# Adaptively normalized block with gated pooling, attention and convolution branches

A Trainium2 kernel in raw Bass, and a series of changes to it. Each change is traced through the code, then its result is given.

The sync queue loads weight and modulation pieces into the `raw` buffers. For each weight piece the scalar engine rounds it into a `wh` slot and the vector engine subtracts to form `wl`, in a ring of four slots. The tensor engine multiplies each tile of a piece as three matmuls per token half, in the opening from `act_h`, `act_l`, `wh` and `wl`. In the opening, four quarters of seven chunks run interleaved: two chunks stay in PSUM accumulators, and five are computed, in the first three quarters, in three rotating banks, copied out by `keep` in the first quarter and summed by `add_part` in the next two. Semaphores such as `loaded`, `high_done`, `raw_done`, `used`, `part_copied` and `h_ready` order the engines.

## The inputs

The reference program's inputs, by name, type and shape:

~~~text
x: float32 [1, 256, 2048]
c: float32 [1, 2048]
norm_g: float32 [1, 2048]
w_ada: float32 [1, 2048, 6144]
b_ada: float32 [1, 6144]
w_in: float32 [1, 2048, 13824]
pool_w: float32 [1, 4, 256, 256]
pool_scale: float32 [1, 1024]
attn_sink: float32 [1, 16]
conv_dw: float32 [1, 31, 1024]
conv_dw_b: float32 [1, 1024]
conv_ln_g: float32 [1, 1024]
conv_ln_b: float32 [1, 1024]
conv_pw: float32 [1, 1024, 1024]
w_branch_pool: float32 [1, 1024, 2048]
w_branch_attn: float32 [1, 1024, 2048]
w_branch_conv: float32 [1, 1024, 2048]
w_out: float32 [1, 2048, 2048]
final_g: float32 [2048]
~~~

## The kernel

This version passes the check below. Parts that the changes do not touch are left out, as marked.

~~~python
import concourse.bass as bass
from concourse import mybir
from contextlib import ExitStack
P = 128
D_MODEL, SEQ = 2048, 256
TH = SEQ // P
KT = D_MODEL // P
COLS = 512
PK = 4
RING = 4
EPS = 1e-6
BRANCH = 1024
BT = BRANCH // P
TAPS = 31
HEADS, KV_HEADS, HEAD_DIM = 16, 4, 64
GROUP = HEADS // KV_HEADS
CHUNK = 64
WINDOWS = (2, 4, 8, 16)
PAD = 16
SLOT = TAPS - 1 + SEQ
COL_POOL_U, COL_POOL_Z, COL_Q, COL_KV, COL_ATTN_Z = 0, 1024, 2048, 3072, 3584
COL_CONV_A, COL_CONV_B, COL_CONV_Z, COL_GATES = 4608, 5632, 6656, 7680
MASKED = -1e30
V_NORM_G, V_B_ADA, V_POOL_SCALE, V_DW_B, V_LN_G, V_LN_B, V_ROWS = 0, 16, 48, 56, 64, 72, 80
CHUNKS = [("a0", 4), ("b0", 4), ("a1", 4), ("b1", 4), ("u0", 4), ("u1", 4), ("zp0", 4), ("zp1", 4),
# ... lines 26 to 30 left out
OPEN = ("a0", "b0", "a1", "b1", "u0", "u1", "zp0")
QUARTERS = 4
WIDTH = len(OPEN)
OPENING = WIDTH * QUARTERS
STAY = 2
NUM, CHUNK_OF, END = {}, {}, {}
_m, _n = 0, 0
for _name, _pieces in CHUNKS:
    for _i in range(_pieces):
        _at = _i * WIDTH + OPEN.index(_name) if _name in OPEN else _m + _i
        CHUNK_OF[_at] = (_name, _i, _pieces)
        END[_name] = _at + 1
# ... lines 43 to 46 left out
M_END = _m
LOADS = [(_kind, 0, _i) for _kind in ("scale", "shift") for _i in range(4)]
for _k in range(QUARTERS):
    for _j in range(WIDTH):
        LOADS += [("weights", WIDTH * _k + _j, 0)]
        if _k + 1 < QUARTERS and 2 <= _j < 6:
            LOADS += [("shift", _k + 1, _j - 2), ("scale", _k + 1, _j - 2)]
GATE_AFTER = (112, 113, 115, 116, 118, 119, 121, 122, 124, 125, 127, 128, 130, 131, 133, 134)
for _m in range(OPENING, M_END):
    LOADS += [("weights", _m, 0)]
    if _m in GATE_AFTER:
        LOADS += [("gate", *divmod(GATE_AFTER.index(_m), 4))]
LOAD_OF = {load: g for g, load in enumerate(LOADS)}
RAWS = 6
SLOT_OF, BEFORE = [], []
_last = {_s: -1 for _s in range(RAWS)}
for _g in range(len(LOADS)):
    _s = _g % RAWS if _g <= LOAD_OF["weights", WIDTH * (QUARTERS - 1), 0] else min(range(RING), key=_last.get)
    SLOT_OF.append(_s)
    BEFORE.append(_last[_s])
    _last[_s] = _g
def load_of(m):
    return LOAD_OF["weights", m, 0]
def by_heads(load):
    return load[0] == "weights" and CHUNK_OF[load[1]][0][:2] == "ba"
def landed(g):
    return sum((32 if by_heads(load) else 16) for s, load in zip(SLOT_OF[:g + 1], LOADS) if s == SLOT_OF[g])
def shifts(g):
    return sum(load[0] == "shift" for load in LOADS[:g + 1])
def raws(g):
    return g + 1 - shifts(g)
HALVED = (1, WIDTH - 2, WIDTH - 1, WIDTH)
TAPS_AT = {m: 4 for m in range(26, 88)}
QUAD = 32
def program(nc, a, out):
    F32 = mybir.dt.float32
    F32R = mybir.dt.float32r
    ALU = mybir.AluOpType
    ACT = mybir.ActivationFunctionType
    AX = mybir.AxisListType.X
    SHARE = 1280
    base = 16512
    KB = 1024
    def at(name, shape, dt, offset):
        return nc.alloc_sbuf_tensor_at(name, shape, dt, offset=base + offset)
    act_h = at("act_h", [P, KT, SEQ], F32R, 0)
    act_l = at("act_l", [P, KT, SEQ], F32R, 16 * KB)
    wh = at("wh", [P, RING, PK, COLS], F32R, 32 * KB)
    wl = at("wl", [P, RING, PK, COLS], F32R, 64 * KB)
    raw = [at(f"raw{s}", [P, PK, COLS], F32, offset * KB) for s, offset in enumerate((96, 104, 112, 120, 128, 184))]
    square_out = at("square_out", [P, D_MODEL], F32, 144 * KB)
    h_tmp = at("h_tmp", [P, PK, SEQ], F32, 136 * KB)
    x_chan = at("x_chan", [P, KT, SEQ], F32, 144 * KB)
    x_tok = at("x_tok", [P, TH, D_MODEL], F32, 160 * KB)
    ada_sums = at("ada_sums", [P, COLS], F32, 176 * KB)
    shift_rows = at("shift_rows", [P, COLS], F32, 178 * KB)
    c_wide = at("c_wide", [P, KT, QUAD], F32, 180 * KB)
    part = {name: at(f"part_{name}", [P, TH, COLS], F32, offset * KB)
            for name, offset in (("a1", 192), ("b1", 196), ("u0", 160), ("u1", 164), ("zp0", 140))}
    vec_rows = at("vec_rows", [P, P], F32, 192 * KB)
    tap_rows = at("tap_rows", [P, BRANCH], F32, 193 * KB)
# ... lines 108 to 171 left out
    with ctx:
        def bank(name, shape):
            return ctx.enter_context(nc.psum_tensor(name, shape, F32))
        def sem(name):
            return ctx.enter_context(nc.semaphore(name))
# ... lines 177 to 238 left out
        SOURCE = {"a0": (w_in, COL_CONV_A), "a1": (w_in, COL_CONV_A + COLS), "b0": (w_in, COL_CONV_B),
# ... lines 240 to 252 left out
        def freed(name):
            return acc_free[NUM[name] % 2], NUM[name] // 2 + 1
        def sums_of(name):
            return acc[NUM[name] % 2] if name in NUM else pa_tok
        PARTS = WIDTH - STAY
        part_banks = [pa[:, 0:COLS], pa[:, COLS:2 * COLS], pb[:, COLS:2 * COLS]]
        def part_turn(m, h):
            return 2 * (PARTS * (m // WIDTH) + m % WIDTH - STAY) + h
        def scale_columns(q):
            return pb[:, 1:1 + PK] if q else pb[:, COLS:COLS + PK]
        def x_side(b):
            return acc[b % 2][:, :, :].rearrange("p h (t s) -> p (h t) s", s=SEQ)
        UNITS = 2 * KV_HEADS
        PAIRS = GROUP // 2
        def unit_pair(u):
            return u // 4
        def unit_heads(u):
            for n in range(GROUP):
                j = n // PAIRS
                yield n, j, 2 * unit_pair(u) + j, PAIRS * (u // 2 % 2) + n % PAIRS
        def score_step(u):
            return 71 + 2 * u
        @block.sync
        def _(sp):
            sp.dma_start(c_in, a["c"][0].rearrange("(p k) -> p k", k=KT)).then_inc(c_loaded, 16)
            for g, (kind, q, i) in enumerate(LOADS):
# ... lines 279 to 282 left out
                if before >= 0 and LOADS[before][0] == "shift":
                    sp.wait_ge(shift_done, shifts(before))
                elif before >= 0:
                    sp.wait_ge(raw_done, raws(before))
# ... lines 287 to 306 left out
            for h in range(TH):
                for n in range(2):
                    cols = slice(SHARE // 2 * n, SHARE // 2 * (n + 1))
                    sp.wait_ge(out_ready, 2 * h + n + 1)
                    sp.dma_start(out_rows[:, h, cols], x_res[:, h, cols]).then_inc(stored, 16)
            sp.wait_ge(stored, 16 * 3 * TH)
        @block.gpsimd
        def _(pool):
            count = [0]
            def chained(ins):
                count[0] += 1
                ins.then_inc(pool_chain, 1)
                pool.wait_ge(pool_chain, count[0])
# ... lines 320 to 328 left out
            nc.gpsimd.iota(inv_count[:, 3, :], pattern=[[1, PAD]], base=1, channel_multiplier=0,
                           allow_small_or_imprecise_dtypes=True).then_inc(counts_ready, 1)
            nc.gpsimd.memset(ones[:, :], 1.0)
            chained(nc.gpsimd.memset(mask[:, :], 0.0))
            nc.gpsimd.memset(mask[0:CHUNK, CHUNK:P], MASKED)
            nc.gpsimd.memset(mask[0:CHUNK, P + 3 * CHUNK:P + 4 * CHUNK], MASKED)
            nc.gpsimd.memset(mask[CHUNK:P, P:P + CHUNK], MASKED).then_inc(consts_ready, 1)
            pool.wait_ge(h_ready, KT)
            pool.dma_start(sinks, a["attn_sink"][0, :].partition_broadcast(P)).then_inc(sink_loaded, 16)
            pool.dma_start(pool_w[:, :, :, :], a["pool_w"][0].rearrange("g (k p) n -> p g k n", p=P)
# ... lines 339 to 348 left out
        def _(act):
            def split(m):
                if m < M_END:
                    g = load_of(m)
                    if m == WIDTH - 1:
                        act.wait_ge(first_loaded, 32)
                    else:
                        act.wait_ge(loaded[SLOT_OF[g]], landed(g))
                    if m >= RING:
                        act.wait_ge(used, m - RING + 1)
                    if m >= M_END - RING:
                        act.wait_ge(weights_gated, m - M_END + RING + 1)
                    low, rest = slice(0, PK // 2), slice(PK // 2, PK)
                    if m in HALVED:
                        nc.scalar.activation(wh[:, m % RING, low, :], raw[SLOT_OF[g]][:, low, :], ACT.Copy
                                             ).then_inc(half_high, 1)
                        act.wait_ge(loaded[SLOT_OF[g]], landed(g))
                        nc.scalar.activation(wh[:, m % RING, rest, :], raw[SLOT_OF[g]][:, rest, :], ACT.Copy
                                             ).then_inc(high_done, 1)
                        return
                    nc.scalar.activation(wh[:, m % RING], raw[SLOT_OF[g]][:, :, :], ACT.Copy).then_inc(high_done, 1)
            def evacuate(name, dst, func):
                act.wait_ge(used, END[name])
                nc.scalar.activation(dst, sums_of(name)[:, :, :], func).then_inc(acc_free[NUM[name] % 2], 1)
            def spread(dst, src, ready, count, signal):
                act.wait_ge(ready, count)
                nc.scalar.activation(dst, src, ACT.Copy).then_inc(signal, 1)
            def by_tiles(bank_):
                return bank_[:, :].rearrange("p (t s) -> p t s", t=4)
            act.wait_ge(c_loaded, 16)
            nc.scalar.activation(c_act, c_in, ACT.Silu).then_inc(c_ready, 1)
            for h in range(TH):
                act.wait_ge(x_loaded[h], 16)
                if h:
                    act.wait_ge(x_squared, h)
                nc.scalar.activation(square_out[:, :], x_tok[:, h, :], ACT.Square,
                                     accum_out=x_sum[:, h:h + 1]).then_inc(x_squared, 1)
            act.wait_ge(var_ready, 1)
            nc.scalar.activation(x_rstd, x_var, ACT.Sqrt).then_inc(root_ready, 1)
            for b in range(4):
                spread(x_chan[:, 4 * b:4 * b + 4, :], x_side(b), x_t, b + 1, x_copied)
            def copy_shift(q):
                spread(shift_rows[:, :], pb[:, 0:COLS], shift_done, 4 * (q + 1), shift_copied)
            def first_split_tile(t):
                act.wait_ge(first_loaded, 16)
                nc.scalar.activation(wh[:, 0, t, :], raw[SLOT_OF[load_of(0)]][:, t, :], ACT.Copy).then_inc(first_high, 1)
            def first_split_rest():
                g = load_of(0)
                tiles = slice(PK // 2, PK)
                act.wait_ge(loaded[SLOT_OF[g]], landed(g))
                nc.scalar.activation(wh[:, 0, tiles, :], raw[SLOT_OF[g]][:, tiles, :], ACT.Copy).then_inc(high_done, 1)
            def modulate_tile(t):
                act.wait_ge(first_products, 1)
                act.wait_ge(mod_ready, 1)
                nc.scalar.activation(act_h[:, t, :], h_tmp[:, t, :], ACT.Identity, bias=mod_shift[:, t:t + 1]
                                     ).then_inc(h_high, 1)
            def modulate_second():
                act.wait_ge(mod_ready, 2)
                act.wait_ge(h_ready, PK)
                for t in range(PK):
                    last = nc.scalar.activation(act_h[:, PK + t, :], x_chan[:, PK + t, :], ACT.Identity,
                                                scale=mod_scale[:, t:t + 1], bias=mod_shift[:, t:t + 1])
                last.then_inc(h_high, PK)
            def modulate(q):
                act.wait_ge(mod_ready, q + 1)
                act.wait_ge(h_ready, PK * q)
                for t in range(PK):
                    last = nc.scalar.activation(h_tmp[:, t, :], x_chan[:, PK * q + t, :], ACT.Identity,
                                                scale=mod_scale[:, t:t + 1], bias=mod_shift[:, t:t + 1])
                last.then_inc(h_full, 1)
                act.wait_ge(h_full, q - 1)
                nc.scalar.activation(act_h[:, PK * q:PK * q + PK, :], h_tmp[:, :, :], ACT.Copy).then_inc(h_high, PK)
            def keep(m):
                act.wait_ge(used, m + 1)
                for h in range(TH):
                    nc.scalar.activation(part[CHUNK_OF[m][0]][:, h, :], part_banks[part_turn(m, h) % 3], ACT.Copy
                                         ).then_inc(part_copied, 1)
            copy_shift(0)
            first_split_tile(0)
            first_split_tile(1)
            modulate_tile(0)
            modulate_tile(1)
            first_split_rest()
            modulate_tile(2)
            modulate_tile(3)
            for k in range(QUARTERS - 1):
                m = WIDTH * k
                split(m + 1)
                split(m + 2)
                if k == 1:
                    keep(m - 1)
                split(m + 3)
                if k == 0:
                    keep(m + 2)
                split(m + 4)
                if k == 0:
                    keep(m + 3)
                split(m + 5)
                if k == 0:
                    keep(m + 4)
                copy_shift(k + 1)
                split(m + 6)
                if k == 0:
                    keep(m + 5)
                if k == 0:
                    modulate_second()
                split(m + 7)
                if k:
                    modulate(k + 1)
            def softmax_exp(u):
                width = P * (u % 2 + 1)
                act.wait_ge(max_ready, u + 1)
                for g in range(GROUP):
                    cols = slice(g * width, (g + 1) * width)
                    nc.scalar.activation(probs[:, cols], probs[:, cols], ACT.Exp, bias=neg_max[:, g:g + 1],
                                         accum_out=denom[:, g:g + 1])
                nc.scalar.activation(sink_exp, sink_exp, ACT.Exp).then_inc(exp_done, 1)
            def copy_probs(u):
                width = COLS * (u % 2 + 1)
                act.wait_ge(probs_td, u + 1)
                nc.scalar.activation(probs_t[:, :, :].rearrange("p k c -> p (k c)")[:, 0:width],
                                     pb[:, 0:width], ACT.Copy).then_inc(probs_copied, 1)
            def take_heads(name, dst, func):
                act.wait_ge(used, END[name])
                for h in range(TH):
                    last = nc.scalar.activation(
                        dst[:, h, :].rearrange("p (g k d) -> p k g d", k=2, g=GROUP),
                        sums_of(name)[:, h, :].rearrange("p (k g d) -> p k g d", k=2, g=GROUP), func)
                last.then_inc(acc_free[NUM[name] % 2], 1)
            def attention_high(p):
                act.wait_ge(attn_ready, 4 * (p + 1))
                act.wait_ge(scores_done, UNITS)
                nc.scalar.activation(y_h[:, 4 * p:4 * p + 4, :], zs_attn[:, 4 * p:4 * p + 4, :], ACT.Copy
                                     ).then_inc(y_high, 1)
            def gate_sigmoid(name, buffer, merges):
                if merges:
                    act.wait_ge(merged_ready, merges)
                evacuate(name, gate_sig[buffer][:, :, :], ACT.Sigmoid)
            def square_result(j, h, ready):
                act.wait_ge(res_ready, ready)
                if j or h:
                    act.wait_ge(res_squared, TH * j + h)
                res = out_tmp[:, h, :] if j == 3 else x_res[:, h, bass.ts(j, COLS)]
                nc.scalar.activation(square_dump, res, ACT.Square,
                                     accum_out=out_sums[:, 4 * h + j:4 * h + j + 1]).then_inc(res_squared, 1)
            for m in range(OPENING - WIDTH - RING + 1, M_END):
                if m == 22:
                    evacuate("b0", glu_b[:, :, :], ACT.Sigmoid)
# ... lines 497 to 499 left out
                if m == 24:
                    act.wait_ge(pads_ready, 1)
                    spread(conv_slots[:, 2:6, TAPS - 1:SLOT], by_tiles(pb), glu_t, 1, glu_copied)
                if m == 27:
                    spread(conv_slots[:, 6:10, TAPS - 1:SLOT], by_tiles(pa), glu_t, 2, glu_copied)
# ... lines 505 to 609 left out
        def _(dve):
            count = [0]
            def chained(ins):
                count[0] += 1
                ins.then_inc(dve_chain, 1)
                dve.wait_ge(dve_chain, count[0])
            def split(m):
                if m in HALVED:
                    low, rest = slice(0, PK // 2), slice(PK // 2, PK)
                    dve.wait_ge(half_high, HALVED.index(m) + 1)
                    nc.vector.tensor_tensor(wl[:, m % RING, low, :], raw[SLOT_OF[load_of(m)]][:, low, :],
                                            wh[:, m % RING, low, :].bitcast(F32), ALU.subtract).then_inc(half_low, 1)
                    dve.wait_ge(high_done, m + 1)
                    nc.vector.tensor_tensor(wl[:, m % RING, rest, :], raw[SLOT_OF[load_of(m)]][:, rest, :],
                                            wh[:, m % RING, rest, :].bitcast(F32), ALU.subtract).then_inc(raw_done, 1)
                elif m < M_END:
                    dve.wait_ge(high_done, m + 1)
                    nc.vector.tensor_tensor(wl[:, m % RING], raw[SLOT_OF[load_of(m)]][:, :, :],
                                            wh[:, m % RING].bitcast(F32), ALU.subtract).then_inc(raw_done, 1)
                    if M_END - RING <= m + 2 < M_END:
                        gate_weights(m + 2)
            def gate_weights(m):
                g = load_of(m)
                dve.wait_ge(loaded[SLOT_OF[g]], landed(g))
                dve.wait_ge(gate_added, QUARTERS)
                weights = raw[SLOT_OF[g]][:, :, :]
                row = gate_rows[:, 3 * COLS:D_MODEL].unsqueeze(1).broadcast_to([P, PK, COLS])
                nc.vector.tensor_tensor(weights, weights, row, ALU.mult).then_inc(weights_gated, 1)
            def low_halves(number, dst_h, dst_l, src):
                dve.wait_ge(y_high, number)
                nc.vector.tensor_tensor(dst_l, src[:, :].rearrange("p (t s) -> p t s", t=4),
                                        dst_h.bitcast(F32), ALU.subtract).then_inc(y_ready, 1)
            def inverse_root(root, var, tmp, number):
                dve.wait_ge(root_ready, number)
                chained(nc.vector.reciprocal(root, root))
                chained(nc.vector.scalar_tensor_tensor(tmp, root, -0.5, root, ALU.mult, ALU.mult))
                chained(nc.vector.tensor_tensor(tmp, tmp, var, ALU.mult))
                chained(nc.vector.scalar_tensor_tensor(root, tmp, 1.5, root, ALU.add, ALU.mult))
            def vectors():
                dve.wait_ge(vec_t, 1)
                nc.vector.tensor_copy(vec[:, :], pa[:, 0:V_ROWS])
                nc.vector.tensor_copy(taps[:, :], pa[:, P:P + TAPS * BT]).then_inc(vec_ready, 1)
                dve.wait_ge(vec_ready, 1)
                scale_b = vec[:, V_B_ADA + KT:V_B_ADA + 2 * KT]
                chained(nc.vector.tensor_scalar(scale_b, scale_b, 1.0, None, ALU.add))
# ... lines 655 to 671 left out
            def first_split_rest():
                tiles = slice(PK // 2, PK)
                dve.wait_ge(high_done, 1)
                nc.vector.tensor_tensor(wl[:, 0, tiles, :], raw[SLOT_OF[load_of(0)]][:, tiles, :],
                                        wh[:, 0, tiles, :].bitcast(F32), ALU.subtract).then_inc(raw_done, 1)
            def first_split_tile(t):
                dve.wait_ge(first_high, t + 1)
                nc.vector.tensor_tensor(wl[:, 0, t, :], raw[SLOT_OF[load_of(0)]][:, t, :], wh[:, 0, t, :].bitcast(F32),
                                        ALU.subtract).then_inc(first_low, 1)
            def modulation_columns(q):
                k = PK * q
                dve.wait_ge(mod_t, q + 1)
                if q:
                    dve.wait_ge(h_high, PK * q)
                    scale_part(q)
                groups = pb[:, 0:COLS].rearrange("p (t g r) -> p t g r", t=PK, g=PK)[:, :, :, 0]
                chained(nc.vector.tensor_reduce(mod_shift, groups, AX, ALU.add))
                nc.vector.tensor_tensor(mod_shift, mod_shift, vec[:, V_B_ADA + k:V_B_ADA + k + 4], ALU.add
                                        ).then_inc(mod_ready, 1)
            def scale_part(q):
                k = PK * q
                chained(nc.vector.tensor_tensor(mod_scale, scale_columns(q), vec[:, V_B_ADA + KT + k:V_B_ADA + KT + k + 4],
                                                ALU.add))
                return nc.vector.tensor_tensor(mod_scale, mod_scale, vec[:, V_NORM_G + k:V_NORM_G + k + 4], ALU.mult)
            def first_scaled():
                dve.wait_ge(x_copied, 1)
                for t in range(PK):
                    last = nc.vector.tensor_scalar(h_tmp[:, t, :], x_chan[:, t, :], mod_scale[:, t:t + 1], None, ALU.mult)
                last.then_inc(first_products, 1)
            def hidden_tile(t):
                dve.wait_ge(first_products, 1)
                dve.wait_ge(mod_ready, 1)
                dve.wait_ge(h_high, t + 1)
                nc.vector.scalar_tensor_tensor(act_l[:, t, :], h_tmp[:, t, :], mod_shift[:, t:t + 1],
                                               act_h[:, t, :].bitcast(F32), ALU.add, ALU.subtract).then_inc(h_ready, 1)
            def hidden_full():
                dve.wait_ge(mod_ready, 2)
                dve.wait_ge(h_ready, PK)
                for t in range(PK):
                    last = nc.vector.tensor_scalar(h_tmp[:, t, :], x_chan[:, PK + t, :], mod_scale[:, t:t + 1],
                                                   mod_shift[:, t:t + 1], ALU.mult, ALU.add)
                chained(last)
            def hidden_low(q):
                dve.wait_ge(h_high, PK * (q + 1))
                nc.vector.tensor_tensor(act_l[:, PK * q:PK * q + PK, :], h_tmp[:, :, :],
                                        act_h[:, PK * q:PK * q + PK, :].bitcast(F32), ALU.subtract).then_inc(h_ready, PK)
            def add_part(m):
                total = part[CHUNK_OF[m][0]]
                dve.wait_ge(used, m + 1)
                dve.wait_ge(part_copied, 2 * PARTS)
                for h in range(TH):
                    nc.vector.tensor_tensor(total[:, h, :], part_banks[part_turn(m, h) % 3], total[:, h, :], ALU.add
                                            ).then_inc(part_added, 1)
            def last_part(name):
                total = part[name][:, :, :]
                dve.wait_ge(used, END[name])
                dve.wait_ge(part_added, 4 * PARTS)
                ins = nc.vector.tensor_tensor(total, sums_of(name)[:, :, :], total, ALU.add)
                if name in NUM:
                    ins.then_inc(acc_free[NUM[name] % 2], 1)
                    dve.wait_ge(*freed(name))
                    nc.vector.engine_nop().then_inc(part_done, 1)
                else:
                    ins.then_inc(part_done, 1)
            dve.wait_ge(c_ready, 1)
            nc.vector.tensor_copy(c_wide[:, :, :], c_act.unsqueeze(2).broadcast_to([P, KT, QUAD])).then_inc(c_spread, 1)
            scale_piece(0, 0)
            dve.wait_ge(x_squared, 2)
            nc.vector.tensor_scalar(x_var, x_sum, 1.0 / D_MODEL, EPS, ALU.mult, ALU.add).then_inc(var_ready, 1)
            dve.wait_ge(var_ready, 1)
            inverse_root(x_rstd, x_var, newton, 1)
            for h in range(TH):
                last = nc.vector.tensor_scalar(x_tok[:, h, :], x_tok[:, h, :], x_rstd[:, h:h + 1], None, ALU.mult)
            last.then_inc(x_scaled, 1)
            scale_piece(0, 1)
            scale_piece(0, 2)
            scale_piece(0, 3)
            vectors()
            dve.wait_ge(first_scale_t, 1)
            chained(scale_part(0))
            first_scaled()
            first_split_tile(0)
            modulation_columns(0)
            first_split_tile(1)
            hidden_tile(0)
            hidden_tile(1)
            first_split_rest()
            hidden_tile(2)
            hidden_tile(3)
            def window_counts():
                dve.wait_ge(counts_ready, 1)
                for g in range(4):
                    chained(nc.vector.tensor_scalar(inv_count[:, g, :], inv_count[:, 3, :], float(WINDOWS[g]), None,
                                                    ALU.min))
                chained(nc.vector.reciprocal(inv_count[:, :, :], inv_count[:, :, :]))
            for k in range(QUARTERS - 1):
                m = WIDTH * k
                split(m + 1)
                split(m + 2)
                if k == 2:
                    add_part(m - 1)
                scale_piece(k + 1, 0)
                if k == 0:
                    window_counts()
                split(m + 3)
                scale_piece(k + 1, 1)
                if k:
                    add_part(m + 2)
                split(m + 4)
                scale_piece(k + 1, 2)
                if k:
                    add_part(m + 3)
                split(m + 5)
                if k:
                    add_part(m + 4)
                scale_piece(k + 1, 3)
                split(m + 6)
                if k:
                    add_part(m + 5)
                modulation_columns(k + 1)
                if k:
                    split(m + 7)
                    hidden_low(k + 1)
                else:
                    hidden_full()
                    hidden_low(k + 1)
                    split(m + 7)
            def conv_tap(i):
                pair, rest = i // (2 * TAPS), i % (2 * TAPS)
# ... lines 801 to 805 left out
                window, tap = conv_slots[:, t + 2, k:k + SEQ], taps[:, TAPS * t + k:TAPS * t + k + 1]
                sums = conv_slots[:, t, 0:SEQ]
                if k == 0:
                    if pair:
                        dve.wait_ge(conv_dve, i - 1)
                    ins = nc.vector.tensor_scalar(sums, window, tap, vec[:, V_DW_B + t:V_DW_B + t + 1],
                                                  ALU.mult, ALU.add)
                else:
# ... lines 814 to 838 left out
            def pool_gated(i):
                half = zs_pool[:, :, bass.ts(i, COLS)]
                dve.wait_ge(pool_mm, i + 1)
                if i:
                    dve.wait_ge(*freed("zp1"))
                else:
                    dve.wait_ge(part_silu, 2)
                nc.vector.tensor_tensor(half, (pb_tok, pa_tok)[i], pool_silu[i][:, :, :], ALU.mult
                                        ).then_inc(pool_z_used, 1)
# ... lines 848 to 870 left out
            def normalize(u):
                width = P * (u % 2 + 1)
                dve.wait_ge(exp_done, u + 1)
                chained(nc.vector.tensor_tensor(denom, denom, sink_exp, ALU.add))
                chained(nc.vector.reciprocal(inv_den, denom))
                heads = probs[:, 0:GROUP * width].rearrange("p (g k) -> p g k", g=GROUP)
                nc.vector.tensor_tensor(heads, heads, inv_den.unsqueeze(2).broadcast_to([P, GROUP, width]), ALU.mult
                                        ).then_inc(probs_ready, 1)
            def attend(u):
                h, tile = u % 2, 4 * unit_pair(u) + PAIRS * (u // 2 % 2)
                dve.wait_ge(pv_done, u + 1)
                dve.wait_ge(z_copied, unit_pair(u) + 1)
                z = zs_attn[:, tile:tile + PAIRS, P * h:P * (h + 1)]
                nc.vector.tensor_tensor(z, pb[:, 0:PAIRS * P].rearrange("p (n q) -> p n q", n=PAIRS), z, ALU.mult
                                        ).then_inc(attn_ready, 1)
            def attention_low(p):
                tiles = slice(4 * p, 4 * p + 4)
                dve.wait_ge(y_high, 3 + p)
                dve.wait_ge(probs_td, UNITS)
                nc.vector.tensor_tensor(y_l[:, tiles, :], zs_attn[:, tiles, :], y_h[:, tiles, :].bitcast(F32), ALU.subtract
                                        ).then_inc(y_ready, 1)
# ... lines 892 to 907 left out
            def gate_piece(q, i):
# ... lines 909 to 912 left out
                for t in range(PK):
# ... lines 914 to 916 left out
                    else:
# ... lines 918 to 921 left out
                        last = nc.vector.scalar_tensor_tensor(gate_sums[:, :], src, column, gate_sums[:, :],
                                                              ALU.mult, ALU.add)
                    last.then_inc(gate_summed if t < PK - 1 else raw_done, 1)
            def residual(j):
                name, cols = f"o{j}", bass.ts(j, COLS)
                dve.wait_ge(used, END[name])
                if j:
                    dve.wait_ge(res_ready, j)
                nc.vector.tensor_tensor(out_tmp[:, :, :], sums_of(name)[:, :, :],
                                        gate_rows[:, cols].unsqueeze(1).broadcast_to([P, TH, COLS]), ALU.mult
                                        ).then_inc(acc_free[NUM[name] % 2], 1)
                dve.wait_ge(*freed(name))
                nc.vector.tensor_tensor(x_res[:, :, cols], x_res[:, :, cols], out_tmp[:, :, :], ALU.add
                                        ).then_inc(res_ready, 1)
            def scale_result(j):
                cols = bass.ts(j, COLS)
                if j == 0:
                    dve.wait_ge(final_loaded, 16)
                dve.wait_ge(res_squared, TH * (j + 1))
                nc.vector.tensor_tensor(x_res[:, :, cols], x_res[:, :, cols],
                                        final_rows[:, cols].unsqueeze(1).broadcast_to([P, TH, COLS]), ALU.mult)
            taps_done = 0
            for m in range(OPENING - WIDTH - RING + 1, M_END):
# ... lines 945 to 1033 left out
                if m in (142, 146, 150):
                    scale_result((m - 142) // 4)
                for i in range(taps_done, taps_done + TAPS_AT.get(m, 0)):
                    conv_tap(i)
                taps_done += TAPS_AT.get(m, 0)
                for u in range(UNITS):
                    if m == score_step(u) + 3:
                        attend(u)
                for u in range(UNITS):
                    if m == score_step(u):
                        score_max(u)
                split(m + RING)
                if m + RING in GATE_AFTER:
                    gate_piece(*divmod(GATE_AFTER.index(m + RING), 4))
            assert taps_done == BT * TAPS
            cols = slice(3 * COLS, D_MODEL)
            for h in range(TH):
                rest = x_res[:, h, cols]
                dve.wait_ge(tile_summed, h + 1)
                nc.vector.tensor_tensor(out_tmp[:, h, :], sums_of("o3")[:, h, :], rest, ALU.add).then_inc(res_ready, 1)
                dve.wait_ge(res_ready, 4 + h)
                nc.vector.tensor_tensor(rest, out_tmp[:, h, :], final_rows[:, cols], ALU.mult)
                dve.wait_ge(res_squared, 3 * TH + h + 1)
                total = out_sum[:, h:h + 1]
# ... lines 1058 to 1062 left out
                for lo in (0, SHARE // 2):
                    some = x_res[:, h, lo:lo + SHARE // 2]
                    nc.vector.tensor_scalar(some, some, out_rstd[:, h:h + 1], None, ALU.mult).then_inc(out_ready, 1)
        @block.tensor
        def _(pe):
            def products(lhs_h, lhs_l, k, slot, i, sums, h, begin, end):
                tokens = slice(P * h, P * (h + 1))
                xh, xl = lhs_h[:, k, tokens], lhs_l[:, k, tokens]
                nc.tensor.matmul(sums, xh, wh[:, slot, i, :], start=begin, stop=False)
                nc.tensor.matmul(sums, xh, wl[:, slot, i, :], start=False, stop=False)
                return nc.tensor.matmul(sums, xl, wh[:, slot, i, :], start=False, stop=end)
            def split_ready(m, i):
                if m in HALVED and i == 0:
                    pe.wait_ge(half_low, HALVED.index(m) + 1)
                elif i == (PK // 2 if m in HALVED else 0):
                    pe.wait_ge(raw_done, raws(load_of(m)))
            def piece(lhs_h, lhs_l, k0, m, sums, first, last):
                for i in range(PK):
                    split_ready(m, i)
                    for h in range(TH):
                        ins = products(lhs_h, lhs_l, k0 + i, m % RING, i, sums[:, h, :], h,
                                       first and i == 0, last and i == PK - 1)
                ins.then_inc(used, 1)
            def first_piece(sums):
                for i in range(PK):
                    if i < PK // 2:
                        pe.wait_ge(first_low, i + 1)
                    if i == PK // 2:
                        pe.wait_ge(raw_done, raws(load_of(0)))
                    if i == 0:
                        pe.wait_ge(h_high, 1)
                        for h in range(TH):
                            tokens = act_h[:, 0, P * h:P * (h + 1)]
                            nc.tensor.matmul(sums[:, h, :], tokens, wh[:, 0, 0, :], start=True, stop=False)
                            nc.tensor.matmul(sums[:, h, :], tokens, wl[:, 0, 0, :], start=False, stop=False)
                        pe.wait_ge(h_ready, 1)
                        for h in range(TH):
                            nc.tensor.matmul(sums[:, h, :], act_l[:, 0, P * h:P * (h + 1)], wh[:, 0, 0, :],
                                             start=False, stop=False)
                        continue
                    pe.wait_ge(h_ready, i + 1)
                    for h in range(TH):
                        ins = products(act_h, act_l, i, 0, i, sums[:, h, :], h, False, False)
                ins.then_inc(used, 1)
            def transpose4(dst, src, ready):
                for t in range(4):
                    for h in range(TH):
                        ins = nc.tensor.transpose(dst[:, SEQ * t + P * h:SEQ * t + P * (h + 1)],
                                                  src(h, t), ident[:, :])
                ins.then_inc(ready, 1)
            def block_of(buf, col=0):
                return lambda h, t: buf[:, h, col + P * t:col + P * (t + 1)]
            def shift_piece(q, i):
                g = LOAD_OF["shift", q, i]
                pe.wait_ge(loaded[SLOT_OF[g]], landed(g))
                if q and i == 0:
                    pe.wait_ge(mod_ready, q)
                for t in range(PK):
                    rows = slice(QUAD * t, QUAD * (t + 1))
                    ins = nc.tensor.matmul(pb[rows, 0:COLS], c_wide[:, PK * i + t, :], raw[SLOT_OF[g]][:, t, :],
                                           start=(i == 0), stop=(i == 3), tile_position=(0, QUAD * t))
                ins.then_inc(shift_done, 1)
            def scale_sums(q):
                pe.wait_ge(raw_done, raws(LOAD_OF["scale", q, 3]))
                pe.wait_ge(consts_ready, 1)
                for t in range(PK):
                    ins = nc.tensor.matmul(scale_columns(q)[:, t:t + 1], ada_sums[:, P * t:P * (t + 1)], ones[:, 0:1],
                                           start=True, stop=True)
                return ins
            def modulation(q):
                pe.wait_ge(shift_copied, q + 1)
                for t in range(PK):
                    ins = nc.tensor.transpose(pb[:, P * t:P * (t + 1)], shift_rows[:, P * t:P * (t + 1)], ident[:, :])
                if q:
                    ins = scale_sums(q)
                ins.then_inc(mod_t, 1)
            def halves(m):
                for h in range(TH):
                    turn = part_turn(m, h)
                    if 3 <= turn < 3 + 2 * PARTS:
                        pe.wait_ge(part_copied, turn - 2)
                    elif turn >= 3:
                        pe.wait_ge(part_added, turn - 2 - 2 * PARTS)
                    for i in range(PK):
                        if h == 0:
                            split_ready(m, i)
                        ins = products(act_h, act_l, PK * (m // WIDTH) + i, m % RING, i, part_banks[turn % 3], h,
                                       i == 0, i == PK - 1)
                ins.then_inc(used, 1)
            def x_transposes(b):
                if b >= 2:
                    pe.wait_ge(x_copied, b - 1)
                dst = x_side(b)
                for t in range(4):
                    for h in range(TH):
                        ins = nc.tensor.transpose(dst[:, t, P * h:P * (h + 1)],
                                                  x_tok[:, h, COLS * b + P * t:COLS * b + P * (t + 1)], ident[:, :])
                ins.then_inc(x_t, 1)
# ... lines 1161 to 1170 left out
            pe.wait_ge(tap_loaded, 16)
            nc.tensor.transpose(pa[:, 0:V_ROWS], vec_rows[0:V_ROWS, :], ident[0:V_ROWS, 0:V_ROWS])
            for t in range(BT):
                ins = nc.tensor.transpose(pa[:, P + TAPS * t:P + TAPS * (t + 1)], tap_rows[0:TAPS, P * t:P * (t + 1)],
                                          ident[0:TAPS, 0:TAPS])
            ins.then_inc(vec_t, 1)
            def busy(columns):
                nc.tensor.matmul(pa[:, COLS:COLS + columns], ident[:, :], x_tok[:, 0, 0:columns], start=True, stop=True)
            busy(2 * P)
            shift_piece(0, 2)
# ... lines 1181 to 1189 left out
            for k in range(QUARTERS - 1):
                if k:
                    pe.wait_ge(h_ready, PK * (k + 1))
                for j in range(WIDTH):
                    m = WIDTH * k + j
# ... lines 1195 to 1202 left out
                    if j == 5:
                        modulation(k + 1)
            pe.wait_ge(h_ready, KT)
            def pool_mix(i):
                pe.wait_ge(mixed_ready, i + 1)
# ... lines 1208 to 1255 left out
            def column_sums(dst, ready):
                nc.tensor.matmul(dst, ones[:, :], ln_stat[:, :], start=True, stop=True).then_inc(ready, 1)
            for m in range(OPENING - WIDTH, M_END - RING):
                name, i, pieces = CHUNK_OF[m]
# ... lines 1260 to 1376 left out
_INPUTS = ["x", "c", "norm_g", "w_ada", "b_ada", "w_in", "pool_w", "pool_scale", "attn_sink", "conv_dw",
           "conv_dw_b", "conv_ln_g", "conv_ln_b", "conv_pw", "w_branch_pool", "w_branch_attn",
           "w_branch_conv", "w_out", "final_g"]
def kernel(**inputs):
# ... lines 1381 to 1385 left out
    for name in _INPUTS:
        array = np.ascontiguousarray(inputs[name])
        arrays[f"in_{name}"] = array
        args[name] = nc.dram_tensor(f"in_{name}", array.shape, mybir.dt.from_np(array.dtype),
                                    kind="ExternalInput").ap()
    out = nc.dram_tensor("out", (1, SEQ, D_MODEL), mybir.dt.float32, kind="ExternalOutput").ap()
# ... lines 1392 to 1395 left out
~~~

## The check

Each version is built for the chip and then run in the instruction-level simulator with its race detector on. The run must end, and the outputs must be finite and agree with the reference within bounds. A version can fail by a data race (a PSUM bank conflict among them), a semaphore race, a deadlock, NaN or inf, wrong values, a read of memory that it has not written, or a refusal by the build. The simulator fills memory that was never written with NaN and refuses most reads of bytes that still belong to an earlier tile.

## Change 1, to the kernel above

~~~diff
--- before.py
+++ after.py
@@ -1085,24 +1085,13 @@
                 ins.then_inc(used, 1)
             def first_piece(sums):
                 for i in range(PK):
+                    pe.wait_ge(h_ready, i + 1)
                     if i < PK // 2:
                         pe.wait_ge(first_low, i + 1)
                     if i == PK // 2:
                         pe.wait_ge(raw_done, raws(load_of(0)))
-                    if i == 0:
-                        pe.wait_ge(h_high, 1)
-                        for h in range(TH):
-                            tokens = act_h[:, 0, P * h:P * (h + 1)]
-                            nc.tensor.matmul(sums[:, h, :], tokens, wh[:, 0, 0, :], start=True, stop=False)
-                            nc.tensor.matmul(sums[:, h, :], tokens, wl[:, 0, 0, :], start=False, stop=False)
-                        pe.wait_ge(h_ready, 1)
-                        for h in range(TH):
-                            nc.tensor.matmul(sums[:, h, :], act_l[:, 0, P * h:P * (h + 1)], wh[:, 0, 0, :],
-                                             start=False, stop=False)
-                        continue
-                    pe.wait_ge(h_ready, i + 1)
                     for h in range(TH):
-                        ins = products(act_h, act_l, i, 0, i, sums[:, h, :], h, False, False)
+                        ins = products(act_h, act_l, i, 0, i, sums[:, h, :], h, i == 0, False)
                 ins.then_inc(used, 1)
             def transpose4(dst, src, ready):
                 for t in range(4):
~~~

The change makes `first_piece` wait for `h_ready` at the top of each tile and compute every tile, tile 0 included, through `products` with `start` set at `i == 0`. Two things are to be checked: whether `h_ready` can reach `i + 1` without any result of `first_piece`, and whether each `sums[:, h, :]` is started exactly once, by its first matmul.

`h_ready` is raised by `hidden_tile(t)` on the vector engine, which waits for `first_products` 1, `mod_ready` 1 and `h_high` t + 1. Ahead of it stand `first_split_tile`, `modulation_columns(0)` and, for tiles 2 and 3, `first_split_rest()`, with waits on `first_high`, `mod_t` and `high_done`. The scalar engine raises `first_high`, `high_done` and `h_high` from DMA counts, `first_products` and `mod_ready`. `mod_t` comes from `modulation(0)`, which the old `pe.wait_ge(h_high, 1)` already needed before the first matmul. `first_piece` signals only through `used`, and none of these waits names `used`. So `h_ready` climbs to 4 alone, and each count i + 1 follows the writes of tile i in both `act_h` and `act_l`.

`products` gives `begin` to its first matmul and `start=False` to the other two. With `begin` as `i == 0`, each `sums[:, h, :]` gets 12 matmuls and only the first has `start`. Each half is 512 fp32 columns, one full 2 KiB bank, so neither start clears the other half's bits.

Verdict: it passes the check.

Result: the version passed the check.

## Change 2, to the kernel above

~~~diff
--- before.py
+++ after.py
@@ -75,7 +75,7 @@
     return sum(load[0] == "shift" for load in LOADS[:g + 1])
 def raws(g):
     return g + 1 - shifts(g)
-HALVED = (1, WIDTH - 2, WIDTH - 1, WIDTH)
+HALVED = (1, WIDTH - 1, WIDTH)
 TAPS_AT = {m: 4 for m in range(26, 88)}
 QUAD = 32
 def program(nc, a, out):
~~~

The change takes `WIDTH - 2` out of `HALVED`, so that piece 5 is split whole instead of in two halves. Two things are to be checked: whether the `half_high` and `half_low` counts drawn from `HALVED.index` still agree on all three engines, and whether the `raw_done` wait in `split_ready` covers all of piece 5 before `halves` reads `wh` and `wl`.

`WIDTH` is 7, so `HALVED` becomes (1, 6, 7). The scalar engine calls `split` in ascending order and raises `half_high` for pieces 1, 6 and 7, giving 1, 2, 3. The vector engine waits for `HALVED.index(m) + 1`, which is 1, 2, 3 for the same pieces, and raises `half_low` in that order. `split_ready` on the tensor engine awaits the same three numbers. All three engines read one tuple, so the counts agree.

Piece 5 now takes the whole path. The scalar engine waits for `used` 2, writes all of `wh[:, 1]` and raises `high_done` once, as its second half did before. The vector engine waits for `high_done` 6, writes all of `wl[:, 1]` and raises `raw_done` once. Load 19 holds piece 5, and `raws(19)` is 20 - 7 = 13: seven scale loads and pieces 0 to 5. `split_ready(5, 0)` waits for that 13 before the first product of `halves(5)`, so all four tiles are written before any is read, and every later `raw_done` count stands.

Verdict: it passes the check.

Result: the version passed the check.

## Change 3, to the kernel above

~~~diff
--- before.py
+++ after.py
@@ -438,10 +438,9 @@
                 if k == 1:
                     keep(m - 1)
                 split(m + 3)
+                split(m + 4)
                 if k == 0:
                     keep(m + 2)
-                split(m + 4)
-                if k == 0:
                     keep(m + 3)
                 split(m + 5)
                 if k == 0:
~~~

The change moves `split(m + 4)` ahead of `keep(m + 2)` in the scalar engine's opening loop, so `keep(m + 2)` and `keep(m + 3)` both follow it. Two things are to be checked: whether the `loaded` and `used` waits of `split(m + 4)` can be met before `keep(m + 2)` raises `part_copied`, and whether `part_copied` still counts copies in the turn order that `halves` assumes.

Only k = 0 is reordered, since both keeps are guarded by it. `split(4)` waits for `used` 1, which `first_piece` raises, while `keep(2)` waits for `used` 3. Piece 4 is load 16, in raw slot 16 % 6 = 4 after load 10. The sync queue needs `raw_done` `raws(10)` = 11 - 4 = 7 for it: four scale loads and pieces 0 to 2. Loads before it ask for no more than `raw_done` 6 and `shift_done` 4. The vector engine calls no `add_part` in the first quarter, so its splits do not wait for `part_copied`. On the tensor engine the first turn that waits for `part_copied` is turn 3, in `halves(3)`. `split(4)` therefore proceeds with `part_copied` at 0.

`keep(2)` copies turns 0 and 1, then `keep(3)` copies turns 2 and 3, so the counts are still 1, 2, 3, 4 in turn order. Turn 3 reuses bank 3 % 3 = 0 after count 1, which is the copy of turn 0, and turn 4 reuses bank 1 after count 2. Each reused bank has been copied out.

Verdict: it passes the check.

Result: the version passed the check.

## Change 4, on top of change 1

~~~diff
--- before.py
+++ after.py
@@ -75,7 +75,7 @@
     return sum(load[0] == "shift" for load in LOADS[:g + 1])
 def raws(g):
     return g + 1 - shifts(g)
-HALVED = (1, WIDTH - 2, WIDTH - 1, WIDTH)
+HALVED = (1, WIDTH - 1, WIDTH)
 TAPS_AT = {m: 4 for m in range(26, 88)}
 QUAD = 32
 def program(nc, a, out):
@@ -438,10 +438,9 @@
                 if k == 1:
                     keep(m - 1)
                 split(m + 3)
+                split(m + 4)
                 if k == 0:
                     keep(m + 2)
-                split(m + 4)
-                if k == 0:
                     keep(m + 3)
                 split(m + 5)
                 if k == 0:
~~~

The change drops `WIDTH - 2` from `HALVED` and puts `split(m + 4)` ahead of `keep(m + 2)` on the scalar engine. Two things are to be checked: whether the waits of `split(m + 4)` can be met while `part_copied` lacks the copies of `keep(m + 2)`, and whether `half_high`, `half_low` and `raw_done` still guard the right pieces on every engine.

At k = 0 the scalar engine now issues `split(4)` before `keep(2)`. `split(4)` needs `used` 1, the increment at the end of `first_piece`, and load 16. That load takes slot 4 from load 10, so the sync queue asks for `raw_done` 7: four scale loads and pieces 0, 1, 2. `first_piece` awaits `h_ready`, `first_low` and `raw_done`, never `part_copied`. The vector engine's `add_part` calls begin only after the first quarter, and `halves(2)` has turns 0 and 1, below the threshold of 3. So both waits are met with `part_copied` at 0, and `keep(2)` then raises it to 2 for the turns that need it.

`HALVED` is (1, 6, 7). `half_high` and `half_low` take 1, 2, 3 for pieces 1, 6, 7, and each wait computes `HALVED.index(m) + 1` from the same tuple. Piece 5 is copied whole after `used` 2, subtracted whole after `high_done` 6, and raises `raw_done` once. `split_ready(5, 0)` waits for `raws(19)` = 20 - 7 = 13, which includes that increment, before any tile of piece 5 is multiplied.

Verdict: it passes the check.

Result: the version passed the check.

## Change 5, on top of change 4

~~~diff
--- before.py
+++ after.py
@@ -438,9 +438,10 @@
                 if k == 1:
                     keep(m - 1)
                 split(m + 3)
+                if k == 0:
+                    keep(m + 2)
                 split(m + 4)
                 if k == 0:
-                    keep(m + 2)
                     keep(m + 3)
                 split(m + 5)
                 if k == 0:
~~~

The change moves `keep(m + 2)` back ahead of `split(m + 4)` for the first quarter and leaves `keep(m + 3)` after it. Two things are to be checked: whether `used` can reach the count of `keep(m + 2)` with only the pieces through `split(m + 3)` issued, and whether `part_copied` still rises in the order in which `halves` reuses `part_banks`.

`keep(2)` waits for `used` 3, the increments of pieces 0, 1 and 2. `first_piece` awaits `raw_done` `raws(8)` = 9 - 4 = 5 and `h_ready` through 4, all fed by code ahead of the quarter loop on the scalar and vector engines. Piece 1 awaits `half_low` 1 and `raws(9)` = 6, and piece 2 awaits `raws(10)` = 7: four scale loads and the splits of pieces 0 to 2. `halves(2)` has turns 0 and 1, so it takes neither the `part_copied` nor the `part_added` wait. The scalar engine has issued `split(1)`, `split(2)` and `split(3)` by then, so `used` 3 needs nothing from `split(4)`.

`keep(2)` raises `part_copied` to 1 and 2 for turns 0 and 1, and `keep(3)` raises it to 3 and 4 for turns 2 and 3. `halves` waits for `turn - 2`: turn 3 returns to bank 0 after count 1, turn 4 to bank 1 after 2, turn 5 to bank 2 after 3. The `split(4)` between the keeps adds nothing to `part_copied`, so every count names the copy of the bank being reused.

Verdict: it passes the check.

Result: the version passed the check.

## Change 6, on top of change 4

~~~diff
--- before.py
+++ after.py
@@ -438,9 +438,10 @@
                 if k == 1:
                     keep(m - 1)
                 split(m + 3)
+                if k == 0:
+                    keep(m + 2)
                 split(m + 4)
                 if k == 0:
-                    keep(m + 2)
                     keep(m + 3)
                 split(m + 5)
                 if k == 0:
@@ -1084,7 +1085,6 @@
                 ins.then_inc(used, 1)
             def first_piece(sums):
                 for i in range(PK):
-                    pe.wait_ge(h_ready, i + 1)
                     if i < PK // 2:
                         pe.wait_ge(first_low, i + 1)
                     if i == PK // 2:
~~~

The change moves `keep(m + 2)` ahead of `split(m + 4)` for the first quarter and removes the `h_ready` wait from `first_piece`. Two things are to be checked: whether `used` can reach the count of `keep(m + 2)` before `split(m + 4)` is issued, and whether the remaining waits order each `first_piece` read of `act_h` and `act_l` after the writes of that tile.

`keep(2)` waits for `used` 3. Pieces 0 to 2 need `raw_done` of no more than `raws(10)` = 11 - 4 = 7, reached by the vector engine's `split(2)`. `halves(2)` has turns 0 and 1, below the first `part_copied` wait at turn 3. That move holds without `split(4)`.

In `first_piece`, tile 0 now waits only for `first_low` 1. `first_split_tile(0)` on the vector engine raises it, and that engine issues it before `modulation_columns(0)`, which raises `mod_ready`. `modulate_tile(0)` on the scalar engine writes `act_h[:, 0, :]` only after `mod_ready` 1. So the tensor engine can run its products on `act_h` tile 0 while `mod_ready` is still 0, and the write then lands behind those reads. In the other direction, `modulate_tile(0)` waits for `first_products` and `mod_ready`, and neither follows a matmul of `first_piece`.

Read and write of `act_h` tile 0 are unordered both ways. `act_l` tile 0 is as bare, but `hidden_tile(0)` writes it only after `h_high` 1, so the `act_h` write meets the reads first. On a chip the products can take values not yet computed.

Verdict: it fails with a data race.

Result: the version failed with a data race.

~~~text
RaceCondition: Single-core race (core 0)
WRITE(act_h_49) without proper synchronization with prior op READ(act_h_49) which is PE instruction #72, but this WRITE is only synchronized with PE instructions through #68.
Prior Instruction I-3116 :  PE Matmult out=[dt.float32@acc_even_set:[[1024, 128], [1, 512]]] in=[dt.float32r@wl_52_set:[[8192, 128], [1, 512]], dt.float32r@act_h_49_set:[[4096, 128], [1, 128]]] start_tensor_calc=False stop_tensor_calc=False tile_size=(128, 128) tile_position=(0, 0) 
Current Instruction I-595 : ACT Activation wait:S[mod_ready]>=1 out=[dt.float32r@act_h_49_set:[[4096, 128], [1, 256]]] in=[dt.float32@h_tmp_60_set:[[1024, 128], [1, 256]], dt.float32@small_116_set+56:[[128, 128], [1, 1]], 1, 0] func=ActivationFunctionType.Identity  update:S[h_high]++1
~~~
